# A change to a kernel

A Trainium2 kernel in raw Bass. Each change is traced through the code before it is run; then its result is given, and at the end why.

## The inputs

From the reference program:

~~~python
D_MODEL = 1024
BATCH = 1
SEQ = 256
DEPTH = 2
HEAD_DIM = 64
DIL_GROUPS = ((128, 1), (512, 4), (2048, 16))
HEADS_PER_DIL_GROUP = 4
N_HEADS_A = HEADS_PER_DIL_GROUP * len(DIL_GROUPS)
N_HEADS_B = 6
N_HEADS_C = 6
N_HEADS = N_HEADS_A + N_HEADS_B + N_HEADS_C
MIX_WIDTH = N_HEADS * HEAD_DIM
WIDTH_A = HEADS_PER_DIL_GROUP * HEAD_DIM
WIDTH_B = N_HEADS_B * HEAD_DIM
WIDTH_C = N_HEADS_C * HEAD_DIM
ROPE_DIM = HEAD_DIM // 4
ROPE_THETA = 500000.0
MOBA_BLOCK = 256
MOBA_TOPK = 3
MOBA_QCHUNK = 32
SB_QBLOCK = 128
D_FF = 4 * D_MODEL
N_BRANCHES = 3
NORM_EPS = 1e-6
IN_COLS = 3 * MIX_WIDTH + N_BRANCHES * D_MODEL
GRID_W = 64
CTX_LEN = 256
MIX_WIDTH_2 = D_MODEL
GROUP_WIDTH = MIX_WIDTH_2 // 2
N_Q_HEADS = GROUP_WIDTH // HEAD_DIM
N_KV_HEADS = N_Q_HEADS // 4
KV_WIDTH = N_KV_HEADS * HEAD_DIM
HYENA_WIDTH = GROUP_WIDTH
HYENA_ORDER = 2
HYENA_SHORT_CONV = 3
HYENA_EMB = 33
HYENA_HIDDEN = 64
HYENA_DECAY_TARGET = 1e-2
HYENA_SHORT_DECAY_PCT = 0.3
Q_BLOCK = 128
def setup_inputs(seed=0):
    out = dict(first_inputs(seed))
    for name, value in second_inputs(seed + 1).items():
        if name != "x":
            out[name + "_2"] = value
    return out
def setup_inputs(seed=0):
    import zlib
    import numpy as np
    out = dict(_drawn_inputs(seed))
    spreads = {}
    factors = {'glob_q_norm_2': 8.0,
     'glob_k_norm_2': 8.0,
     'hy_conv_b_2': 2.932,
     'win_q_norm_2': 8.0,
     'win_k_norm_2': 8.0,
     'win_sink_2': 8.0,
     'nat_q_norm_2': 8.0,
     'nat_k_norm_2': 8.0,
     'nat_rpb_2': 36.111}
    for name, (base, spread) in spreads.items():
        noise = np.random.default_rng([zlib.crc32(name.encode()), seed]).standard_normal(out[name].shape)
        drawn = base * np.exp(spread * noise) if base else spread * noise
        out[name] = jnp.asarray(drawn.astype(out[name].dtype))
    for name, factor in factors.items():
        out[name] = (out[name] * factor).astype(out[name].dtype)
    return out
~~~

## The kernel

This version passes the check below. Parts that the changes do not touch are left out, as marked.

~~~python
import math
from contextlib import ExitStack
import numpy as np
import concourse.bass as bass
from concourse import mybir
F32 = mybir.dt.float32
F32R = mybir.dt.float32r
ACT = mybir.ActivationFunctionType
ALU = mybir.AluOpType
AX_X = mybir.AxisListType.X
P = 128
SEQ = 256
D = 1024
KD = D // P
TILES = SEQ // P
DH = 64
SCALE = DH ** -0.5
# ... lines 18 to 21 left out
MIX = HEADS * DH
# ... lines 23 to 33 left out
GW = QH * DH
# ... lines 35 to 59 left out
def constants():
    f = np.float32
    i = np.arange(P)
    c = {"ident": np.eye(P, dtype=f)}
# ... lines 64 to 104 left out
    tt = np.linspace(0.0, 1.0, SEQ, dtype=f)[:, None]
# ... lines 106 to 109 left out
    c["positions"] = np.ascontiguousarray(np.concatenate([tt, np.cos(a), -np.sin(a)], 1).astype(f).T[:, taps_at])
    deltas = np.linspace(math.log(1e-2) / 1.5, math.log(1e-2) / 0.3, HY, dtype=f)
    decay = np.exp((-tt * np.abs(deltas)).astype(f)).astype(f)
# ... lines 113 to 138 left out
class Signal:
# ... lines 140 to 145 left out
    def by(self, *key):
        self.count += 1
        assert self.value[key] == self.count, (self.sem, key)
        return self.sem, self.count
# ... lines 150 to 158 left out
    def settle(self):
        self.eng.wait_ge(*self.last)
def two_blocks(nc, A, C, out):
    ctx = ExitStack()
    with ctx:
        def sb(name, shape):
            return ctx.enter_context(nc.sbuf_tensor(name, shape, F32))
        def sem(name):
            return ctx.enter_context(nc.semaphore(name))
        raw = sb("raw", [P, SLOTS, HALF])
        w_high = ctx.enter_context(nc.sbuf_tensor("w_high", [P, SPLITS, QUARTER], F32R))
        w_low = ctx.enter_context(nc.sbuf_tensor("w_low", [P, SPLITS, QUARTER], F32R))
        X = sb("X", [P, T4, D])
        ident = sb("ident", [P, P])
        ones = sb("ones", [P, P])
        rope_a = sb("rope_a", [P, TILES, ROPE])
        g_cols = sb("g_cols", [P, 3, LAYERS, KD])
        final_cols = sb("final_cols", [P, KD])
        stat = sb("stat", [P, 4, 4, 2])
        spread = sb("spread", [P, P])
        nstat = sb("nstat", [P, 4, T4 * QH])
        small = sb("small", [P, 64])
        rope_b = sb("rope_b", [P, TILES, DH])
        eps_col = sb("eps_col", [P, 2])
        ada_t = sb("ada_t", [P, LAYERS, ADA, 2])
        ada_bias = sb("ada_bias", [P, LAYERS, ADA])
        gain = sb("gain", [P, KD, 2])
        cond = sb("cond", [P, KD, 32])
        cond_e = sb("cond_e", [P, KD, 2])
        sink = sb("sink", [P, QH])
        sink_neg = sb("sink_neg", [P, QH])
        head_gain = sb("head_gain", [P, 6, DH])
        conv_w = sb("conv_w", [P, 4, HY_CH])
        hid = sb("hid", [P, 8])
        hidden_out = sb("hidden_out", [P, SEQ])
        hy_cols = sb("hy_cols", [P, 5, 4])
        arena_cols = 30720
        arena_at = (nc.sbuf_base + 31) // 32 * 32
        arena = sb("arena", [P, arena_cols])
        scores_cols, acts_cols = 4 * 768, 4 * KD * SEQ
        acts_r = nc.alloc_sbuf_tensor_at("acts_r", [P, acts_cols], F32R, offset=arena_at + 4 * scores_cols)
        hidden_r = nc.alloc_sbuf_tensor_at("hidden_r", [P, 2 * FF // P * SEQ], F32R,
                                           offset=arena_at + 4 * (scores_cols + acts_cols))
        keys_r = nc.alloc_sbuf_tensor_at("keys_r", [P, 2 * D], F32R, offset=arena_at + 4 * 28 * D)
        rel_rows = nc.dram_tensor("rel_rows", (GRID_W, QH * REL_R, GRID_W), F32, kind="Internal").ap()
        def carve(at, *shape, of=arena, start=0):
            n = int(np.prod(shape))
            assert at[0] + n <= arena_cols, (at[0] + n)
            v = of[:, at[0] - start:at[0] - start + n]
            at[0] += n
            if len(shape) == 2:
                v = v.rearrange("p (a b) -> p a b", a=shape[0])
            elif len(shape) == 3:
                v = v.rearrange("p (a b c) -> p a b c", a=shape[0], b=shape[1])
            elif len(shape) == 4:
                v = v.rearrange("p (a b c d) -> p a b c d", a=shape[0], b=shape[1], c=shape[2])
            return v
        at = [0]
# ... lines 217 to 229 left out
        at = [qkv_at + 2 * FF // P * SEQ]
        mask_a = carve(at, G_A, SEQ)
        mask_b = carve(at, SEQ)
        mask_c = carve(at, 3, P)
        tri = carve(at, P)
        up_tmp = carve([0], 2, 2, 512)
        gates = carve([qkv_at], TILES, 3, D)
        uT = carve([qkv_at], 2, FF // P, SEQ, of=hidden_r, start=qkv_at)
        xn1 = carve([qT_at], TILES, D)
        rope_tmp = carve([qT_at + 4 * D], 4, TILES, ROT, ROPE // 2)
        merged = carve([qT_at + 2 * D], TILES, D)
        gated = carve([qT_at + 4 * D], 2, 512)
        final_g = carve([27 * D], D)
        final_g2 = carve([28 * D], D)
        assert 27 * D == qkv_at + 2 * FF // P * SEQ
        qkT_end = qT_at + 2 * MIX // P * SEQ
        spread1 = carve([qkT_end], SEQ)
        PT[0] = carve([qkT_end + SEQ], 768)
        assert qkT_end + SEQ + 768 <= 27 * D
        xn_ctx = carve([0], TILES, D)
# ... lines 250 to 255 stand in the diff
        hT2 = carve(at, 2, KD, N4, of=acts_r, start=base)
        q_at = at[0]
        q2 = carve(at, T4, GW)
        kv2 = carve(at, T4, 2 * KVH * DH)
        k2d = carve([at[0]], T4, KVH, 2 * DH)
        qT2 = carve(at, 2, QH // 2, N4, of=hidden_r, start=qkv_at)
        uc_at = at[0]
        uc = carve(at, HY_CH, N4)
        ag_at = at[0]
        ag = carve(at, 4, N4)
        hg = carve(at, 4, N4)
        assert at[0] == 28 * D
        kT2 = carve([at[0]], 2, KVH, N4, of=keys_r, start=at[0])
        at[0] += D
        at[0] += D
        S4 = carve([0], 4, N4)
        PT2 = carve([4 * N4], 2, N4)
        o2T = carve([q_at], QH // 2, N4)
        oT2 = ag
        xn2 = carve([uc_at], T4, D)
        mod_tmp = carve([uc_at + 4 * D], 2, N4)
        at = [base]
# ... lines 278 to 287 left out
        at = [29 * D]
# ... lines 289 to 295 left out
        assert q_at + 3 * D == 14336 and uc_at == 18432
# ... lines 297 to 306 left out
        at = [base + 8 * D]
        wq_at = at[0]
        wq = carve(at, TILES, GW)
        nq = carve(at, TILES, GW)
        kv3 = carve(at, T4, 2 * KVH * DH)
        k3d = carve(at, T4, KVH, 2 * DH)
        nk_at = at[0]
        nk = carve(at, T4, GW)
        nv = carve(at, T4, GW)
        in_acts = lambda n, *shape: carve([n], *shape, of=acts_r, start=base)
        in_hidden = lambda n, *shape: carve([n], *shape, of=hidden_r, start=qkv_at)
        assert at[0] == 19 * D and nk_at == 15 * D
        wqT = in_hidden(19 * D, QH // 2, SEQ), in_hidden(14 * D, QH // 2, SEQ)
        wkT = in_acts(base + 6144, KVH, N4), in_acts(base + 7168, KVH, N4)
        nkT = in_acts(base + 4096, QH // 2, N4), in_hidden(20 * D, QH // 2, N4)
        nqT = in_hidden(22 * D, QH // 2, SEQ), in_hidden(23 * D, QH // 2, SEQ)
        at[0] = 24 * D
        wgT = carve([wq_at + 1024], 4, SEQ)
        ngT = carve([nk_at + 1024], 4, SEQ)
        gate_b1 = carve(at, 1, D)
        bias_at = at[0]
        rel_bias = carve(at, TILES, QH, SEQ)
# ... lines 329 to 334 stand in the diff
        yT3r = in_acts(base + 4096, 2, 4, SEQ)
        xn3 = carve([bias_at], T4, D)
        hT3x = carve([base], 2, KD, SEQ, of=acts_r, start=base)
        hT3c = carve([20 * D], 2, KD, SEQ, of=hidden_r, start=qkv_at)
        mod_tmp3 = carve([wq_at], 2, N4)
        banks = [ctx.enter_context(nc.psum_tensor(f"bank{b}", [P, 512], F32)) for b in range(BANKS)]
        bank_filled = [sem(f"bank_filled{b}") for b in range(BANKS)]
        bank_emptied = [sem(f"bank_emptied{b}") for b in range(BANKS)]
        half_loaded = [sem(f"half_loaded{s}") for s in range(SLOTS)]
        high_ready = sem("high_ready")
        split_ready = sem("split_ready")
        gates_split = sem("gates_split")
        quarter_used = sem("quarter_used")
        high_taken = sem("high_taken")
        x_loaded = sem("x_loaded")
        context_loaded = sem("context_loaded")
        ident_loaded = sem("ident_loaded")
        first_gain_loaded = sem("first_gain_loaded")
        x_left_loaded = sem("x_left_loaded")
        first_quarter_loaded = sem("first_quarter_loaded")
# ... lines 355 to 388 left out
        pair_inverted = Signal(sem("pair_inverted"), soft_pairs + [(l, i) for l in (2, 3) for i in range(len(units_of_block2(l - 2)) // 2)])
# ... lines 390 to 438 left out
        assert PAIRS == len(units_of_block2(1)) // 2
# ... lines 440 to 454 left out
        def filled(*key):
            b, n = number[key]
            return bank_filled[b], n + 1
# ... lines 458 to 490 left out
        def _(pe):
            mm, tr = nc.tensor.matmul, nc.tensor.transpose
# ... lines 493 to 501 left out
            def close_bank(ins, *key):
                ins.then_inc(filled(*key)[0], 1)
                counts["order"] += 1
                position[key] = counts["order"]
# ... lines 506 to 519 left out
            def product(o, left, right, start, stop):
                (lh, ll), (rh, rl) = left, right
                mm(o, lh, rh, start=start, stop=False)
                mm(o, lh, rl, start=False, stop=False)
                return mm(o, ll, rh, start=False, stop=stop)
            def tiles_of(x, width=P):
                return lambda k, t: (x[:, 0, k, t * P:(t + 1) * P], x[:, 1, k, t * P:(t + 1) * P])
            def norm_transposes(n, scales, x0, tiles, per_bank):
                pe.wait_ge(*scales_ready.at(n))
                for b in range(KD // per_bank):
                    o = open_bank("hT", n, b)
                    for kk in range(per_bank):
                        k = b * per_bank + kk
                        for t in range(tiles):
                            c = (kk * tiles + t) * P
                            ins = mm(o[:, c:c + P], X[:, x0 + t, k * P:(k + 1) * P], scales[:, t, 0:P], start=True, stop=True)
                    close_bank(ins, "hT", n, b)
            def x_transposes(n, banks_of, *added):
                for group in added:
                    pe.wait_ge(*emptied(*group))
                for b in banks_of:
                    o = open_bank("hT", n, b)
                    for kk in range(2):
                        k = 2 * b + kk
                        for t in range(TILES):
                            c = (kk * TILES + t) * P
                            ins = tr(o[:, c:c + P], X[:, t, k * P:(k + 1) * P], ident[:, :])
                    close_bank(ins, "hT", n, b)
            def tokens_by_features(slab, name, acts, tiles, width=512, among=ANY_BANK, ready=None, during=None, apart=False,
# ... lines 549 to 556 left out
                for k, t in order:
# ... lines 558 to 568 left out
                    if k == KD - 1:
                        close_bank(ins, *group, t)
# ... lines 571 to 575 left out
            def run(steps):
                for _ in steps:
                    pass
# ... lines 579 to 583 left out
            def ada_group():
# ... lines 585 to 589 left out
                for h in range(2):
# ... lines 591 to 593 left out
                    for j in range(4):
                        ins = mm(o[32 * j:32 * (j + 1), :], cond[:, 4 * h + j, :], w[:, j, :], start=h == 0, stop=h == 1)
                    half_used[n] = filled("ada", g)
                close_bank(ins, "ada", g)
            def ada_turn():
# ... lines 599 to 602 left out
                for f in range(4):
                    ins = tr(o[:, f * P:(f + 1) * P], ada_rows[:, f * P:(f + 1) * P], ident[:, :])
                close_bank(ins, "adaT", g)
            def hidden_product(n):
# ... lines 607 to 613 left out
                close_bank(mm(o[0:(HID, P)[n], 0:SEQ], w, x, start=True, stop=True), "f", n)
# ... lines 615 to 620 left out
            for l in range(LAYERS):
# ... lines 622 to 629 left out
                for c in range(9):
# ... lines 631 to 640 left out
                    for _ in range(4):
# ... lines 642 to 646 left out
                        for m in range(4):
                            ch, tt = 2 * b + m // 2, m % 2
                            ins = tr(o[:, m * P:(m + 1) * P], qkv[:, j, tt, ch * P:(ch + 1) * P], ident[:, :])
                        close_bank(ins, *key)
# ... lines 651 to 655 left out
                def head(j, h, cols):
                    half = DH * (h % 2)
                    return qkT[half:half + DH, j, h // 2, cols]
# ... lines 659 to 666 left out
                def scores(i):
# ... lines 668 to 670 left out
                    if kind == "A" and t:
# ... lines 672 to 674 left out
                        ins = mm(third[:, SEQ:2 * SEQ], head(0, hd, slice(P, SEQ)), head(1, hd, keys), start=True, stop=True)
                        ins.then_inc(third_scored.by(l, i)[0], 1)
                    o = [open_bank("s", l, i, side, among=ATTENTION_BANKS) for side in range(2)]
                    if kind == "A":
                        span = (t + 1) * P
                        for g in range(G_A - t):
                            for side in range(2):
                                hd = g * N_A + 2 * p + side
                                ins = mm(o[side][:, g * span:(g + 1) * span], head(0, hd, slice(t * P, (t + 1) * P)),
                                         head(1, hd, slice(0, span)), start=True, stop=True)
                                if g == G_A - t - 1:
                                    close_bank(ins, "s", l, i, side)
                        if t:
                            hd = 2 * N_A + 2 * p
                            pe.wait_ge(*third_scored.at(l, i))
                            ins = mm(third[:, 0:SEQ], head(0, hd, slice(P, SEQ)), head(1, hd, keys), start=True, stop=True)
                            close_bank(ins, "s2", l, i)
                    elif kind == "B":
                        for tt in range(TILES):
                            for side in range(2):
                                hd = 12 + 2 * p + side
                                ins = mm(o[side][:, tt * P:tt * P + (tt + 1) * P], head(0, hd, slice(tt * P, (tt + 1) * P)),
                                         head(1, hd, slice(0, (tt + 1) * P)), start=True, stop=True)
                                if tt:
                                    close_bank(ins, "s", l, i, side)
                    else:
                        for kt in range(TILES):
                            for side in range(2):
                                hd = ROT + 2 * p + side
                                ins = mm(o[side][:, kt * SEQ:SEQ + kt * P], head(1, hd, slice(kt * P, (kt + 1) * P)),
                                         head(0, hd, slice(kt * P, SEQ)), start=True, stop=True)
                                if kt:
                                    close_bank(ins, "s", l, i, side)
                def second(i):
                    kind, p, t = U[i]
                    if kind == "C":
                        for side in range(2):
# ... lines 712 to 714 left out
                            mm(o[:, 0:SEQ], tri, sp[:, 0:SEQ], start=True, stop=False)
                            mm(o[:, P:SEQ], ones[:, :], sp[:, SEQ:SEQ + P], start=False, stop=True)
                            ins = mm(o[:, SEQ:SEQ + P], tri, sp[:, SEQ:SEQ + P], start=True, stop=True)
                            close_bank(ins, "p", l, i, side)
                        return
                    blocks = blocks_of_pair(kind, t)
                    for side in range(2):
                        pe.wait_ge(*probs_ready.at(l, i, side))
                        o = open_bank("p", l, i, side, among=ATTENTION_BANKS)
                        for b in range(min(4, blocks)):
                            ins = tr(o[:, b * P:(b + 1) * P], S[:, i % 2, side, b * P:(b + 1) * P], ident[:, :])
                        close_bank(ins, "p", l, i, side)
                    if blocks > 4:
                        o = open_bank("p", l, i, 2, among=ATTENTION_BANKS)
                        for side in range(2):
                            for b in range(4, blocks):
                                at_b = (2 * side + b - 4) * P
                                ins = tr(o[:, at_b:at_b + P], S[:, i % 2, side, b * P:(b + 1) * P], ident[:, :])
                        close_bank(ins, "p", l, i, 2)
                def values(i):
                    kind, p, t = U[i]
                    v = lambda hd, jt: qkv[:, 2, jt, hd * DH:(hd + 1) * DH]
# ... lines 737 to 740 left out
                        for side in range(2):
                            pe.wait_ge(*stick_weights.at(l, i, side))
                    else:
                        for b in range(3 if blocks > 4 else 2):
                            pe.wait_ge(*emptied("p", l, i, b))
                        pe.wait_ge(*pair_inverted.at(l, i))
                    o = open_bank("o", l, i, among=ATTENTION_BANKS)
                    half = [o[side * DH:(side + 1) * DH, :] for side in range(2)]
                    if kind == "A":
                        for b in range(blocks):
                            g, jt = b // (t + 1), b % (t + 1)
                            for side in range(2):
                                mm(half[side][:, 0:P], v(g * N_A + 2 * p + side, jt), PT[side][:, b * P:(b + 1) * P],
                                   start=b == 0, stop=b == blocks - 1)
                    else:
                        first = 12 if kind == "B" else ROT
                        for jt in range(TILES):
                            for side in range(2):
                                ins = mm(half[side][:, jt * P:SEQ], v(first + 2 * p + side, jt), PT[side][:, jt * SEQ:SEQ + jt * P],
                                         start=jt == 0, stop=jt == 1)
# ... lines 761 to 769 stand in the diff
                for i in range(len(U) + 1):
                    ended_in[(l, "at")] = []
                    if i < len(U):
                        scores(i)
                    advance(filler, 4)
                    if i:
                        second(i - 1)
                    advance(filler, 4)
                    if i:
                        values(i - 1)
                    advance(filler, 0 if i < len(U) else 1000)
                    ended_in[(l, i)] = ended_in[(l, "at")]
                ada_group()
                kinds_k = (range(0, 2), range(2, 5), range(5, 8))
                def turn_merged(c):
                    pe.wait_ge(*merged_ready.at(l, c))
                    for b in range(2 * c, 2 * c + 2):
                        o = open_bank("mT", l, b)
                        for m in range(4):
                            k, t = 2 * b + m // 2, m % 2
                            ins = tr(o[:, m * P:(m + 1) * P], merged[:, t, k * P:(k + 1) * P], ident[:, :])
                        close_bank(ins, "mT", l, b)
# ... lines 792 to 797 left out
                for c in range(2):
                    for k in range(KD):
# ... lines 800 to 807 left out
                        for t in range(TILES):
# ... lines 809 to 813 left out
                            if end:
                                close_bank(ins, *group)
# ... lines 816 to 826 left out
                for m in range(16):
# ... lines 828 to 832 left out
                    for j in range(2):
# ... lines 834 to 840 left out
                        if j:
                            close_bank(ins, "up", l, m)
                        end_quarter(key, ins, *(("up", l, m) if j else ()))
                for c in range(2):
                    for t in range(TILES):
                        open_bank("down", l, t, c)
                    for k in range(FF // P):
# ... lines 848 to 858 left out
                        for t in range(TILES):
                            group = ("down", l, t, c)
                            ins = product(bank(*group)[:, :], tiles_of(uT)(k, t), (wh[:, k % 2, :], wl[:, k % 2, :]), k == 0, k == FF // P - 1)
                            if k == FF // P - 1:
                                close_bank(ins, *group)
                        if k % 2:
                            end_quarter(key, ins, *(group if k == FF // P - 1 else ()))
            def gate_rows(l, sequences):
                pe.wait_ge(*ada_ready.at(l))
                for s in range(sequences):
                    for c in range(2):
                        o = open_bank("gateB", l, s, c, among=HYENA_BANKS if l else ANY_BANK)
                        for k in range(4):
                            gate = ada_t[:, l, 2 * KD + 4 * c + k, s:s + 1].to_broadcast([P, P])
                            ins = mm(o[:, k * P:(k + 1) * P], gate, ident[:, :], start=True, stop=True)
                        close_bank(ins, "gateB", l, s, c)
# ... lines 875 to 880 left out
            def feature_groups(l, j, n):
                for c in range(4):
# ... lines 883 to 886 left out
                    for k in range(KD):
                        ins = product(o[:, 0:n], (wh[:, k, :], wl[:, k, :]), (rows[:, 0, k, 0:n], rows[:, 1, k, 0:n]),
                                      k == 0, k == KD - 1)
                        if k == KD - 1:
                            close_bank(ins, *group)
# ... lines 892 to 894 left out
            def turn_heads(l, j, src, chunks, tiles, per_bank, only=None, among=ANY_BANK):
                pe.wait_ge(*heads_ready.at(l, j))
                for b in range(chunks // per_bank) if only is None else (only,):
                    o = open_bank("heads", l, j, b, among=among)
                    for m in range(per_bank):
                        for t in range(tiles):
                            ins = tr(o[:, (m * tiles + t) * P:(m * tiles + t + 1) * P], src(b * per_bank + m, t), ident[:, :])
                    close_bank(ins, "heads", l, j, b)
# ... lines 903 to 914 left out
            def attention2(l, filler, per_pair):
                U = units_of_block2(l)
                def scores(i):
# ... lines 918 to 929 left out
                    for n, (qp, kp) in enumerate(((0, 0), (1, 0), (0, 1))):
                        for side in range(2):
                            rows = slice(DH * side, DH * (side + 1))
# ... lines 933 to 938 left out
                            ins = mm(o[side][:, 0:N4 - first], q[rows, h // 2, t * P:(t + 1) * P], k[rows, first:N4],
                                     start=n == 0, stop=n == 2)
                            if n == 2:
                                close_bank(ins, "s", 2 + l, u + side)
# ... lines 943 to 945 left out
                def second(u):
                    pe.wait_ge(*probs_at(2 + l, u))
                    o = open_bank("p", 2 + l, u, 0, among=ATTENTION_BANKS)
                    for n, _ in enumerate(blocks_of(u)):
                        ins = tr(o[:, n * P:(n + 1) * P], S4[:, u % 4, n * P:(n + 1) * P], ident[:, :])
                    close_bank(ins, "p", 2 + l, u, 0)
                def values(i):
                    u = 2 * i
                    kind = U[u][0]
                    if i == 0 or U[u - 1][0] != kind:
                        for tt in range(T4):
                            pe.wait_ge(*emptied("in2", l, {"G": 1, "W": 1, "N": 4}[kind], tt))
                    for side in range(2):
                        pe.wait_ge(*emptied("p", 2 + l, u + side, 0))
                    pe.wait_ge(*pair_inverted.at(2 + l, i))
                    o = open_bank("o", 2 + l, i, among=ATTENTION_BANKS)
                    blocks = blocks_of(u)
                    for n, b in enumerate(blocks):
                        for side in range(2):
                            h = U[u + side][1]
                            if kind == "G":
                                v = kv2[:, b, (KVH + h // 4) * DH:(KVH + h // 4 + 1) * DH]
                            elif kind == "W":
                                v = kv3[:, b, (KVH + h // 4) * DH:(KVH + h // 4 + 1) * DH]
# ... lines 970 to 979 stand in the diff
                        scores(i)
                    if i:
                        second(2 * i - 2)
                        second(2 * i - 1)
                    if i in late_heads[l]:
                        turn_late_heads(l, *late_heads[l][i])
                    advance(filler, per_pair if i < PAIRS else 1000)
                    if i:
                        values(i - 1)
                    ended_in[(2 + l, i)] = ended_in[(2 + l, "at")]
            def out2(l, tiles, first, second, ready=None):
                acts = lambda k, t: tiles_of(first)(k, t) if k < 4 else tiles_of(second)(k - 4, t)
                for c in range(2):
                    run(tokens_by_features(("out2", l, c), "out2", acts, tiles, ready=None if c else ready, apart=l == c == 1))
            def part_of_tiles(slab, name, acts, tiles, ready=None, during=None, steps=range(KD), among=ANY_BANK):
                for k in steps:
                    key = slab + (k // 4, k // 2 % 2)
                    if k % 2 == 0:
                        wh, wl = (w.rearrange("p (k n) -> p k n", k=2) for w in split(*key))
                    if during:
# ... lines 1000 to 1002 left out
                    for t in tiles:
# ... lines 1004 to 1007 left out
                        if k == KD - 1:
                            close_bank(ins, *group)
# ... lines 1010 to 1023 left out
            assert ada_turned[0] == ADA_GROUPS
# ... lines 1025 to 1035 left out
            def taps_products(od):
                for odd in (1, 0):
                    for t in (0, 1):
                        o = open_bank("tap", od, odd, t)
                        ins = mm(o[:, :], hidden[1][:, t * P:(t + 1) * P], w3[2 * od + odd], start=True, stop=True)
                        close_bank(ins, "tap", od, odd, t)
            def energy_product(od):
                pe.wait_ge(*(squares_summed_1, 1) if od else taps_summed.at(0))
                o = open_bank("energy", od)
                for c in range(4):
                    ins = mm(o[:, c:c + 1], squares[od][:, 0, c * P:(c + 1) * P], ones[:, 0:1], start=True, stop=True)
                close_bank(ins, "energy", od)
            def delta_rows(od):
                pe.wait_ge(*emptied("energy", od))
                o = open_bank("delta", od)
                for c in range(4):
                    ins = mm(o[0:1, c * P:(c + 1) * P], hy_delta[:, c:c + 1], ident[:, :], start=True, stop=True)
                close_bank(ins, "delta", od)
            def filter_spectra(od, which, t):
                pe.wait_ge(*(emptied("tap", od, which, t) if which or t else emptied("delta", od)))
                o = open_bank("spec", od, which, t)
                ins = mm(o[:, :], turns_filter[:, which, t, :], all_taps[od][:, which, t, :], start=True, stop=True)
                close_bank(ins, "spec", od, which, t)
            def turn_z():
                for c in range(4):
                    o = open_bank("zg", c)
                    for s in range(2):
                        for odd in range(2):
                            n = (2 * s + odd) * P
                            ins = tr(o[:, n:n + P], folded[c][:, odd, s, :], ident[:, :])
                    close_bank(ins, "zg", c)
            def turn_gate():
                for c in range(4):
                    pe.wait_ge(gate_scaled, c + 1)
                    o = open_bank("zg", 4 + c)
                    for s in range(2):
                        for odd in range(2):
                            n = (2 * s + odd) * P
                            ins = tr(o[:, n:n + P], folded[4 + c][:, odd, s, :], ident[:, :])
                    close_bank(ins, "zg", 4 + c)
            def transform(od, s):
                for c in range(4):
                    pe.wait_ge(*(z_ready.at(s) if od else emptied("zg", c)))
                for m in range(2):
                    for odd in range(2):
                        o = open_bank("zf", od, s, m, odd, among=HYENA_BANKS if od else ANY_BANK)
                        turn = turns_ahead[:, odd, m, :]
                        close_bank(mm(o[:, :], turn, Z[:, s, odd, :], start=True, stop=True), "zf", od, s, m, odd)
            def transform_back(s):
                pe.wait_ge(*spectrum_ready.at(0, s, 1))
                for odd in range(2):
                    o = open_bank("z1", s, odd)
                    for m in range(2):
                        ins = mm(o[:, :], turns_back[:, odd, m, :], Y[s][:, 2 * m + odd, :], start=m == 0, stop=m == 1)
                    close_bank(ins, "z1", s, odd)
            def features_back(s):
                pe.wait_ge(*spectrum_ready.at(1, s, 1))
                for c2 in range(2):
                    o = open_bank("y2", s, c2, among=HYENA_BANKS)
                    for odd in range(2):
                        for cc in range(2):
                            c, n = 2 * c2 + cc, (2 * odd + cc) * P
                            for m in range(2):
                                ins = mm(o[:, n:n + P], Y[s][:, 2 * m + odd, c * P:(c + 1) * P], turns_back[:, odd, m, :],
                                         start=m == 0, stop=m == 1)
                    close_bank(ins, "y2", s, c2)
# ... lines 1102 to 1163 left out
        def _(act):
# ... lines 1165 to 1224 left out
            for l in range(LAYERS):
# ... lines 1226 to 1246 left out
                if l == 0:
                    act.wait_ge(cond_loaded, 2 * 16)
                    run(A_(cond_e[:, :, :], cond[:, :, 0:2], ACT.Exp, scale=-1.0), cond_exp.by(0))
# ... lines 1250 to 1277 left out
                def exponents_of(i):
                    kind, p, t = U[i]
                    for side in range(2):
                        st = stat[:, (2 * i + side) % 4, :, :]
# ... lines 1282 to 1292 left out
                        if kind == "A":
                            w = blocks_of_pair(kind, t) * P
                            run(A_(s[:, 0:w], s[:, 0:w], ACT.Exp, bias=st[:, 1, 0:1], scale=SCALE, accum_out=st[:, 2, 0:1]),
                                probs_ready.by(l, i, side))
                        else:
                            for tt in range(TILES):
                                x = s[:, tt * P:tt * P + (tt + 1) * P]
                                run(A_(x, x, ACT.Exp, bias=st[:, 1, tt:tt + 1], scale=SCALE, accum_out=st[:, 2, tt:tt + 1]),
                                    probs_ready.by(l, i, side) if tt else None)
# ... lines 1302 to 1397 left out
            def copy_and_square(dst, l, j, t, n):
# ... lines 1399 to 1402 left out
                w = n if j in (0, 3) else KVH * DH
                at = squares_at[l, j] + t * w
                run(A_(arena[:, at:at + w], bank(*key)[:, 0:w], ACT.Square), emptied(*key))
            def heads_rsqrt(l, j, n):
                act.wait_ge(*heads_squared.at(l, j))
                run(A_(nstat[:, 1, 0:n], nstat[:, 0, 0:n], ACT.Ln, bias=eps_col[:, 0:1], scale=1.0 / DH))
# ... lines 1409 to 1444 left out
            def attention2(l):
# ... lines 1446 to 1451 left out
                for i in range(PAIRS + 1):
# ... lines 1453 to 1458 left out
                    for u in (2 * i, 2 * i + 1) if i < PAIRS else ():
                        kind, h, t = U[u]
                        n = SEQ if kind == "G" and t >= TILES else N4
                        st = stat[:, u % 4, :, :]
# ... lines 1463 to 1465 left out
                        if kind == "W":
                            run(A_(st[:, 2, 1:2], sink[:, h:h + 1], ACT.Exp, bias=st[:, 1, 0:1]))
                        src = bank("s", 2, u)[:, 0:n] if kind == "G" else S4[:, u % 4, 0:n]
                        run(A_(S4[:, u % 4, 0:n], src, ACT.Exp, bias=st[:, 1, 0:1], scale=SCALE, accum_out=st[:, 2, 0:1]),
# ... lines 1470 to 1489 left out
            for t in range(T4):
                copy_and_square(kv2[:, t, :], 0, 1, t, 2 * KVH * DH)
# ... lines 1492 to 1565 left out
            for t in range(T4):
                copy_and_square(kv3[:, t, :], 1, 1, t, 2 * KVH * DH)
# ... lines 1568 to 1588 left out
        def _(dve):
# ... lines 1590 to 1598 left out
            def norm_finish(n, tiles, xn, x0=0, also=None):
# ... lines 1600 to 1611 left out
                for tt in range(tiles):
                    run(V.tensor_scalar(xn[:, tt, 0:P], ident[:, :], nstat[:, 2, x0 + tt:x0 + tt + 1], None, ALU.mult),
                        scales_ready.by(n) if tt == tiles - 1 else None)
# ... lines 1615 to 1646 left out
            def modulation(l):
                run.settle()
                b = ada_bias[:, l, :].unsqueeze(2).to_broadcast([P, ADA, 2])
# ... lines 1650 to 1653 left out
                g = g_cols[:, 2, l, :].unsqueeze(2).to_broadcast([P, KD, 2])
# ... lines 1655 to 1692 left out
            for l in range(LAYERS):
# ... lines 1694 to 1705 left out
                for j in range(2):
# ... lines 1707 to 1718 left out
                    for t in range(TILES):
                        hd = qkv[:, j, t, 0:ROT * DH].rearrange("p (h d) -> p h d", h=ROT)
                        x1, x2 = hd[:, :, 0:h3], hd[:, :, h3:ROPE]
                        cos = rope_a[:, t, 0:h3].unsqueeze(1).to_broadcast([P, ROT, h3])
                        sin = rope_a[:, t, h3:ROPE].unsqueeze(1).to_broadcast([P, ROT, h3])
# ... lines 1724 to 1741 left out
                def condition():
# ... lines 1743 to 1745 left out
                    run(V.reciprocal(cond_e[:, :, :], cond_e[:, :, :]))
                    run.settle()
                    run(V.tensor_tensor(cond[:, :, 0:2], cond[:, :, 0:2], cond_e[:, :, :], ALU.mult), cond_ready_s.by("done"))
# ... lines 1749 to 1753 left out
                def maximum(i):
                    kind, p, t = U[i]
                    st = stat[:, 2 * i % 4:2 * i % 4 + 2, :, :]
                    if i >= 2:
                        scores_free(i - 2)
                    for side in range(2):
# ... lines 1760 to 1764 left out
                        elif kind == "A":
                            n, w = G_A - t, (t + 1) * P
                            run(V.tensor_tensor_reduce(s[:, 0:n * w].rearrange("p (g n) -> p g n", g=n),
                                                       b[:, 0:n * w].rearrange("p (g n) -> p g n", g=n),
                                                       mask_a[:, 0:n, SEQ - w:SEQ], 1.0, -3e38, ALU.add, ALU.max, st[:, side, 0, 0:1]),
                                emptied("s", l, i, side))
                        else:
                            for tt in range(TILES):
                                at_t, w = tt * P, (tt + 1) * P
                                run(V.tensor_tensor_reduce(s[:, at_t:at_t + w], b[:, at_t:at_t + w], mask_b[:, SEQ - w:SEQ],
                                                           1.0, -3e38, ALU.add, ALU.max, st[:, side, 0, tt:tt + 1]),
                                    emptied("s", l, i, side) if tt else None)
                    if kind == "A" and t:
                        dve.wait_ge(*filled("s2", l, i))
                        for side in range(2):
                            run(V.tensor_tensor_reduce(S[:, i % 2, side, 512:768], bank("s2", l, i)[:, side * SEQ:(side + 1) * SEQ], mask_a[:, 2, :],
                                                       1.0, -3e38, ALU.add, ALU.max, st[:, side, 0, 1:2]),
                                emptied("s2", l, i) if side else None)
                        run.settle()
                        run(V.tensor_tensor(st[:, :, 0, 0:1], st[:, :, 0, 0:1], st[:, :, 0, 1:2], ALU.max))
                    if kind != "C":
                        n = 1 if kind == "A" else 2
                        run.settle()
                        run(V.tensor_scalar(st[:, :, 1, 0:n], st[:, :, 0, 0:n], -SCALE, None, ALU.mult), bias_ready.by(l, i))
# ... lines 1789 to 1791 left out
                        for side in range(2):
                            s, b = S[:, i % 2, side, :], bank("p", l, i, side)
                            dve.wait_ge(*filled("p", l, i, side))
                            run(V.tensor_tensor(s[:, 384:768], s[:, 0:384], b[:, 0:384], ALU.subtract), emptied("p", l, i, side))
                        return
                    n = min(4, blocks_of_pair(kind, t)) * P
                    if i:
                        dve.wait_ge(*filled("o", l, i - 1))
                    dve.wait_ge(*filled("p", l, i, 1))
                    run(V.tensor_copy(PT[1][:, 0:n], bank("p", l, i, 1)[:, 0:n]), emptied("p", l, i, 1))
                def stick_sums(i):
                    if U[i][0] == "C":
                        for side in range(2):
                            s = S[:, i % 2, side, :]
                            dve.wait_ge(*softplus_part.at(l, i, side))
                            run(V.scalar_tensor_tensor(out=s[:, 384:768], in0=s[:, 0:384], scalar=0.0, in1=s[:, 384:768],
                                                       op0=ALU.max, op1=ALU.add), stick_summed.by(l, i, side))
                def invert_sums(i):
                    kind, p, t = U[i]
                    if kind != "C":
                        n = 1 if kind == "A" else 2
# ... lines 1813 to 1819 stand in the diff
                        o = bank("o", l, i)
                        n = (1 if kind == "A" else 2) * P
                        dst = o_feat[:, p, t * P:(t + 1) * P] if kind == "A" else o_feat[:, 2 + p, :]
                        dve.wait_ge(*sum_spread.at(l, i))
                        run(V.tensor_tensor(dst, o[:, 0:n], spread1[:, 0:n], ALU.mult), emptied("o", l, i))
                def take_heads_low(br):
                    k = slice(*((0, 2), (2, 5), (5, 8))[br])
                    take_low(oT, (slice(None), k), o_feat[:, k, :], heads_split.by(l, br), "oT", l, br)
                floored, exponents = [], []
                def gate_floor(key):
                    _, _, c, t = key
                    n = len(floored)
                    floored.append(gates[:, t, (c - 9) // 2, (c - 9) % 2 * 512:((c - 9) % 2 + 1) * 512])
                    splits.due(*key)
                    dve.wait_ge(*gate_sized.at(l, n))
                    run(V.tensor_scalar(floored[n], bank(*key)[:, :], nstat[:, 2, t:t + 1], 0.0, ALU.mult, ALU.min), emptied(*key))
                def gate_exponents():
                    run.settle()
                    while len(exponents) < len(floored):
                        n = len(exponents)
# ... lines 1840 to 1955 left out
            token_rstd, sums = nstat[:, 2, 0:TILES], nstat[:, 0, 8:8 + TILES]
            for n in range(2):
                run(V.tensor_tensor(sums, sums, token_rstd, ALU.mult), gained_sum.by(5) if n else None)
                run.settle()
            def heads_norm(l, j, x, tiles, heads, g, rope, dup, ready, dues=()):
# ... lines 1961 to 1970 left out
                sq = arena[:, at:at + n * DH]
# ... lines 1972 to 1975 left out
                run(V.tensor_reduce(nstat[:, 0, 0:n], sq.rearrange("p (a d) -> p a d", d=DH), AX_X, ALU.add), heads_squared.by(l, j))
# ... lines 1977 to 1979 left out
                run(V.tensor_scalar(v, v, 1.0 / DH, EPS, ALU.mult, ALU.add))
# ... lines 1981 to 1984 left out
                for t in range(tiles):
                    r = y[:, t * heads:(t + 1) * heads].unsqueeze(2).to_broadcast([P, heads, DH])
# ... lines 1987 to 1989 left out
                if g is not None:
                    gb = head_gain[:, g, :].unsqueeze(1).to_broadcast([P, heads, DH])
# ... lines 1992 to 1995 left out
                if rope:
                    hd = DH // 2
                    for t in range(TILES):
                        x0, x1 = x3[:, t, :, 0:DH:2], x3[:, t, :, 1:DH:2]
                        cos = rope_b[:, t, 0:hd].unsqueeze(1).to_broadcast([P, heads, hd])
                        sin = rope_b[:, t, hd:DH].unsqueeze(1).to_broadcast([P, heads, hd])
# ... lines 2002 to 2013 left out
                if dup is not None:
                    for half in range(2):
                        ins = V.tensor_copy(dup.rearrange("p t h (a d) -> p t h a d", a=2)[:, :, :, half, :], x3)
                        run(ins, heads_ready.by(l, j) if half else None)
# ... lines 2018 to 2055 left out
            def attention2(l):
                U = units_of_block2(l)
                def maximum(u):
                    kind, h, t = U[u]
                    st = stat[:, u % 4, :, :]
# ... lines 2061 to 2066 left out
                    if kind == "G":
                        run(V.tensor_reduce(st[:, 0, 0:1], b[:, 0:n], AX_X, ALU.max))
                        run.settle()
                        run(V.tensor_scalar(st[:, 1, 0:1], st[:, 0, 0:1], -SCALE, None, ALU.mult), bias_ready.by(2 + l, u))
                        return
                    m = mask_w[:, t, :] if kind == "W" else rel_bias[:, t, h, :]
                    run(V.tensor_tensor_reduce(S4[:, u % 4, 0:SEQ], b[:, 0:SEQ], m, 1.0, -3e38, ALU.add, ALU.max, st[:, 0, 0:1]))
                    run(V.tensor_tensor_reduce(S4[:, u % 4, SEQ:N4], b[:, SEQ:N4], no_mask, 1.0, -3e38, ALU.add, ALU.max,
                                               st[:, 0, 1:2]), emptied("s", 2 + l, u))
                    run.settle()
                    run(V.tensor_reduce(st[:, 1, 1:2], st[:, 0, 0:2], AX_X, ALU.max))
                    run.settle()
                    if kind == "W":
                        run(V.tensor_scalar(st[:, 1, 0:1], st[:, 1, 1:2], -SCALE, sink_neg[:, h:h + 1], ALU.mult, ALU.min),
                            bias_ready.by(2 + l, u))
                    else:
                        run(V.tensor_scalar(st[:, 1, 0:1], st[:, 1, 1:2], -SCALE, None, ALU.mult), bias_ready.by(2 + l, u))
                def invert_sums(i):
                    st = stat[:, 2 * i % 4:2 * i % 4 + 2, :, :]
                    sums = st[:, :, 2, 0:1]
                    for u in (2 * i, 2 * i + 1):
                        dve.wait_ge(*probs_at(2 + l, u))
                    if U[2 * i][0] == "W":
# ... lines 2090 to 2096 stand in the diff
                    dst = {"G": o2T, "W": o3T, "N": y3T}[kind][:, h // 2, t * P:(t + 1) * P]
                    dve.wait_ge(*sum_spread.at(2 + l, i))
                    run(V.tensor_tensor(dst, o[:, 0:P], spread[:, :], ALU.mult), emptied("o", 2 + l, i))
                def finish_gates(i):
                    if l == 0:
                        for key in ended_in[(2, i - 1)] if i else ended_in[(2, "before")][1:]:
                            take_features(0, key)
                        return
                    for key in ended_in[(3, i - 2)] if i >= 2 else ():
                        silu_finish(1, key)
                for i in range(PAIRS + 2):
                    if l == 0 and i == 14:
                        dve.wait_ge(rows_folded, 8)
                    if 1 <= i <= PAIRS:
                        invert_sums(i - 1)
                    if i - 1 in late_heads[l]:
                        take_head_low(l, *late_heads[l][i - 1])
                    if i < PAIRS:
                        maximum(2 * i)
                        maximum(2 * i + 1)
# ... lines 2117 to 2157 left out
            heads_norm(0, 1, kv2[:, :, 0:KVH * DH], T4, KVH, 1, True, k2d, [("in2", 0, 1, t) for t in range(T4)])
# ... lines 2159 to 2205 left out
            def twice(x):
                return x.unsqueeze(1).to_broadcast([P, 2, HY])
# ... lines 2208 to 2280 left out
            heads_norm(1, 1, kv3[:, :, 0:KVH * DH], T4, KVH, 3, True, k3d, [("in2", 1, 1, t) for t in range(T4)],
# ... lines 2282 to 2298 left out
        def _(pool):
            run = Steps(pool, pool_step)
            G = nc.gpsimd
            G.memset(cond[:, :, :], 0.0).then_inc(cond_zeroed, 1)
# ... lines 2303 to 2334 left out
            assert len(loads) == LATE, len(loads)
            pool.wait_ge(*qk_roped.at(0, 1))
            with nc.allow_non_contiguous_dma("small vectors, once"):
                pool.wait_ge(cond_zeroed, 1)
                pool.dma_start(cond[:, :, 0], A["c_2"][0].rearrange("(k p) -> p k", p=P)).then_inc(cond_loaded, 16)
                pool.dma_start(cond[:, :, 1], A["c_ctx_2"].rearrange("(k p) -> p k", p=P)).then_inc(cond_loaded, 16)
# ... lines 2341 to 2415 left out
            for t in range(TILES):
                for h in range(QH):
                    b = rel_bias[:, t, h, :].rearrange("p (r c) -> p r c", r=ROWS)
                    ins = G.tensor_tensor(b, b, mask_n.unsqueeze(1).to_broadcast([P, ROWS, GRID_W]), ALU.add)
# ... lines 2420 to 2433 left out
        def _(sp):
            x_rows = A["x"][0].rearrange("(t p) n -> p t n", p=P)
            sp.dma_start(ident[:, :], C["ident"]).then_inc(ident_loaded, 16)
# ... lines 2437 to 2439 left out
            assert len(masks) == MASKS, len(masks)
# ... lines 2441 to 2510 left out
~~~

## The check

Each version is built for the chip and then run in the instruction-level simulator with its race detector on. The run must end, and the outputs must be finite and agree with the reference within bounds. A version can fail by a data race, a semaphore race, a deadlock, NaN or inf, wrong values, a read of memory that it has not written, or a refusal by the build. The simulator fills memory that was never written with NaN and refuses most reads of bytes that still belong to an earlier tile.

## Change 1, to the kernel above

~~~diff
--- before.py
+++ after.py
@@ -250,6 +250,7 @@
         ctx_tmp = carve([2 * D], 2, SEQ)
         assert qT_at + 2 * MIX // P * SEQ <= qkv_at + 2 * FF // P * SEQ
         gate_log = carve(at, 2, 512)
+        inverses1 = carve(at, TILES, P)
         rel_pad = carve([at[0] - 2 * GRID_W], 2 * GRID_W)
         rel_toep = carve([qT_at + 2 * D], GRID_W, GRID_W)
         at = [base]
@@ -329,6 +330,8 @@
         mask_w = carve(at, TILES, SEQ)
         mask_n = carve(at, GRID_W)
         no_mask = carve(at, SEQ)
+        inverses2 = carve(at, P)
+        assert 29 * D + 960 - SEQ <= bias_at + 4 * D + 1024 - 192
         o3T = carve([wq_at], QH // 2, SEQ)
         y3T = carve([nk_at], QH // 2, SEQ)
         oT3r = in_acts(base + 6144, 2, 4, SEQ)
@@ -761,9 +764,7 @@
                     if kind != "C":
                         n = 1 if kind == "A" else 2
                         for tt in range(n):
-                            for side in range(2):
-                                inverse = stat[:, (2 * i + side) % 4, 3, tt:tt + 1].to_broadcast([P, DH])
-                                ins = mm(half[side][:, (n + tt) * P:(n + tt + 1) * P], inverse, ident[:, :], start=True, stop=True)
+                            ins = mm(o[:, (n + tt) * P:(n + tt + 1) * P], inverses1[:, tt, :], ident[:, :], start=True, stop=True)
                     close_bank(ins, "o", l, i)
                 U = pairs_of_block1()
                 filler = gate_groups()
@@ -970,10 +971,7 @@
                             else:
                                 v = nv[:, b, h * DH:(h + 1) * DH]
                             mm(o[side * DH:(side + 1) * DH, 0:P], v, PT2[:, side, n * P:(n + 1) * P], start=n == 0, stop=n == len(blocks) - 1)
-                    for side in range(2):
-                        inverse = stat[:, (u + side) % 4, 3, 1:2].to_broadcast([P, DH])
-                        ins = mm(o[side * DH:(side + 1) * DH, P:2 * P], inverse, ident[:, :], start=True, stop=True)
-                    close_bank(ins, "o", 2 + l, i)
+                    close_bank(mm(o[:, P:2 * P], inverses2, ident[:, :], start=True, stop=True), "o", 2 + l, i)
                 for i in range(PAIRS + 1):
                     ended_in[(2 + l, "at")] = []
                     if i < PAIRS:
@@ -1813,7 +1811,12 @@
                         st = stat[:, 2 * i % 4:2 * i % 4 + 2, :, :]
                         for side in range(2):
                             dve.wait_ge(*probs_ready.at(l, i, side))
-                        run(V.reciprocal(st[:, :, 3, 0:n], st[:, :, 2, 0:n]), pair_inverted.by(l, i))
+                        run(V.reciprocal(st[:, :, 3, 0:n], st[:, :, 2, 0:n]))
+                        run.settle()
+                        if i:
+                            dve.wait_ge(*filled("o", l, i - 1))
+                        run(V.tensor_copy(inverses1[:, 0:n, :].rearrange("p t (s d) -> p s t d", s=2),
+                                          st[:, :, 3, 0:n].unsqueeze(3).to_broadcast([P, 2, n, DH])), pair_inverted.by(l, i))
                 def take_values(i):
                     kind, p, t = U[i]
                     if kind != "C":
@@ -2090,7 +2093,12 @@
                         sums = st[:, :, 3, 0:1]
                         run(V.tensor_reduce(sums, st[:, :, 2, 0:2], AX_X, ALU.add))
                         run.settle()
-                    run(V.reciprocal(st[:, :, 3, 1:2], sums), pair_inverted.by(2 + l, i))
+                    run(V.reciprocal(st[:, :, 3, 1:2], sums))
+                    run.settle()
+                    if i:
+                        dve.wait_ge(*filled("o", 2 + l, i - 1))
+                    run(V.tensor_copy(inverses2.rearrange("p (s d) -> p s d", s=2), st[:, :, 3, 1:2].to_broadcast([P, 2, DH])),
+                        pair_inverted.by(2 + l, i))
                 def take_values(i):
                     kind, h, t = U[2 * i]
                     o = bank("o", 2 + l, i)
~~~

### Trace

1. The diff, in order.
   - Block 1 layout: `inverses1 = carve(at, TILES, P)`, 256 columns of `arena`, taken after `gate_log`. `rel_pad`, placed relative to `at[0]`, moves up by 256.
   - Late layout: `inverses2 = carve(at, P)`, 128 columns after `no_mask`, plus an assert.
   - PE block 1 `values`: two 64-column broadcast matmuls per `tt` become one with `inverses1[:, tt, :]` as stationary operand, into the "o" bank.
   - PE block 2 `values`: the same with `inverses2`, columns P:2P.
   - DVE block 1 `invert_sums`: the reciprocal loses its signal. A settle, a wait on `filled("o", l, i - 1)` and a copy into `inverses1` follow, and the copy carries `pair_inverted`.
   - DVE block 2 `invert_sums`: the same into `inverses2`.

2. Space for `inverses1`. From 27*D = 27648, `mask_a` takes 3*256 = 768, `mask_b` 256, `mask_c` 384 and `tri` 128, giving 29184. `gate_log` takes 1024, to 30208. `inverses1` is 30208..30464. `arena_cols` is 30720, so `carve`'s assert holds. The allocation of `arena` itself does not grow.

3. `rel_pad` now starts at 30464 - 128 = 30336, in the `tt` = 1 half of `inverses1`. It formerly covered the end of `gate_log`. Its writer and reader are in omitted lines, so whether its new place meets an attention write is undecided, and nothing rests on it.

4. Space for `inverses2`. `at[0] = 24 * D` = 24576. `gate_b1` ends at 25600 (`bias_at`), `rel_bias` 2*8*256 ends at 29696, `mask_w` 30208, `mask_n` 30272, `no_mask` 30528, and `inverses2` is 30528..30656. This fits in 30720. The new assert reads 29696 + 960 - 256 = 30400 <= 25600 + 4096 + 1024 - 192 = 30528, which is true. The build gets past both.

5. The PE hunks. The formula is lhsT.T @ rhs, with lhsT = `inverses1[:, tt, :]` [128 tokens, 128] and rhs = `ident`. Output row m, column t is inverse[t, m], where m < 64 is side 0 and m >= 64 side 1. That equals the two half matmuls. In block 2, columns P:2P take `inverses2` the same way. On the has_written bits, the Trainium skill's PSUM page says `first_mm` clears bits and not data; the value sums in columns 0:n*P are already complete when the new matmul starts, as they were before. Values unchanged.

6. The DVE operands. `inverses1[:, 0:n, :]` rearranged to p s t d is [128, 2, n, 64]; the source `st[:, :, 3, 0:n].unsqueeze(3)` is [128, 2, n, 1], broadcast to [128, 2, n, 64]. Block 2 has `st[:, :, 3, 1:2]` [128, 2, 1] to [128, 2, 64]. Both are SBUF to SBUF, one input, shapes equal. `run.settle()` waits for the reciprocal's completion, so the vector read after write is covered.

7. Could a second write of `inverses1` meet the matmul that reads the previous contents? For i = 1, the DVE waits on `filled("o", l, 0)`. `close_bank` attaches that increment to the last matmul of `values(0)`, which is the inverse matmul. PE matmuls complete in program order, so the read is over. i = 0 has no wait, and its earlier readers belong to a previous layer, behind later phases. The write to read direction goes through `pair_inverted`, now on the copy. Closed.

8. Could the new wait hang? In block 2 the PE runs scores(i), second(i-1), values(i-1). At DVE step i+1, `invert_sums(i)` needs `filled("o", 2+l, i-1)`. `values(i-1)` needs `pair_inverted(i-1)`, given at DVE step i, and the "p" banks emptied for pair i-1. None of these requires `invert_sums(i)` in the printed lines. In block 1 the passing code already has `dve.wait_ge(*filled("o", l, i - 1))` before copying `PT[1]` of unit i, so that wait is only moved earlier. The loop that orders it is omitted, but no cycle shows.

9. Who else owns columns 30528..30656 while `attention2` runs? `attention2` is used for l = 0 and l = 1, and the new copy has no condition on l. In the layer 0 layout, `assert at[0] == 28 * D` precedes `kT2 = carve([at[0]], 2, KVH, N4, of=keys_r, start=at[0])`. KVH = 8 // 4 = 2 and N4 = 512, so `kT2` has 2048 columns, 28672..30720. `keys_r` is allocated at `arena_at + 4 * 28 * D` with 2*D columns: the same bytes.
   The sizes check: `q_at` = 11264, plus 2048 + 1024 + 4096 gives `uc_at` = 18432, as asserted; 18432 + 6144 + 2048 + 2048 = 28672.

10. Offset inside `kT2`: 30528 - 28672 = 1856 = 1024 + 512 + 320. `inverses2` therefore covers the low part of key head 1, tokens 320..447. `mask_w`, `no_mask` and their neighbours share this region too, but they serve layer 1; `inverses2` is the one written by layer 0's attention.

11. Are those bytes live? The score loop runs `((0, 0), (1, 0), (0, 1))` for (qp, kp) and reads `k[rows, first:N4]`. The third product reads the low keys. For context queries n = SEQ, so `first` is 256, and for the others the range is the full 512; both contain 320..447. Values use `KVH + h // 4`, so heads 4..7 use key head 1: half of the 16 pairs. The lines binding `k` to `kT2` are omitted, but it is the only transposed key buffer of the G layout.

12. Ordering, pair by pair. The PE issues scores(i+1) before values(i), and only values(i) waits for `pair_inverted.at(2 + l, i)`. The DVE writes `inverses2` for pair i after the probabilities of pair i and `filled("o", 2+l, i-1)`; the latter follows scores(i) on the PE but not scores(i+1). Thus the write for i and the `kT2` reads of scores(i+1) have no wait either way. With i = 0 the write waits only for probabilities of units 0 and 1. With i = 7 the write can meet scores(8), and with i = 14, scores(15). Whatever the head order, eight pairs read key head 1, so at least seven have a predecessor whose write is unordered with them.

13. The data is damaged as well: after one such copy the low key residuals are softmax inverses, and later scores add q times that number, so finite wrong outputs would follow. The detector should meet the unordered write and read first, inside layer 0 attention.

14. Forecast: the arithmetic, shapes and signals of the rewrite hold, but `inverses2` sits on live `kT2` bytes in block 2's first layer. The race is expected on every schedule where pairs follow each other, ahead of wrong values. The residual doubt is the omitted binding of `k`.

Verdict before the run: it fails with a data race (chance of passing: 7 in 100).

### Result

The version read memory that it had not written, or went out of bounds.

~~~text
RuntimeError: Attempt to read data for sbuf tensor keys_r_51 (id: 36) accessed memory that's potentially conflicting with
  - arena (line 165, 
~~~

## Trying a fix

Steps 9 to 12 found this fault. The message, cut after `arena (line 165, `, names a read of `keys_r`, the tensor under `kT2`, on bytes that conflict with `arena`, through which `inverses2` is carved. The repair can supply 128 columns that are dead throughout block 2's attention: `cond` qualifies once every "ada" product is complete.

~~~diff
--- before.py
+++ after.py
@@ -184,5 +184,7 @@
         ada_bias = sb("ada_bias", [P, LAYERS, ADA])
         gain = sb("gain", [P, KD, 2])
-        cond = sb("cond", [P, KD, 32])
+        cond_cols = sb("cond_cols", [P, KD * 32])
+        cond = cond_cols[:, 0:KD * 32].rearrange("p (k n) -> p k n", k=KD)
+        inverses2 = cond_cols[:, 0:P]
         cond_e = sb("cond_e", [P, KD, 2])
         sink = sb("sink", [P, QH])
@@ -251,6 +253,6 @@
         assert qT_at + 2 * MIX // P * SEQ <= qkv_at + 2 * FF // P * SEQ
         gate_log = carve(at, 2, 512)
+        rel_pad = carve([at[0] - 2 * GRID_W], 2 * GRID_W)
         inverses1 = carve(at, TILES, P)
-        rel_pad = carve([at[0] - 2 * GRID_W], 2 * GRID_W)
         rel_toep = carve([qT_at + 2 * D], GRID_W, GRID_W)
         at = [base]
@@ -331,6 +333,4 @@
         mask_n = carve(at, GRID_W)
         no_mask = carve(at, SEQ)
-        inverses2 = carve(at, P)
-        assert 29 * D + 960 - SEQ <= bias_at + 4 * D + 1024 - 192
         o3T = carve([wq_at], QH // 2, SEQ)
         y3T = carve([nk_at], QH // 2, SEQ)
~~~

`cond` keeps its 256 columns, so the space total is unchanged, and `kT2` is no longer written through `arena`. `assert ada_turned[0] == ADA_GROUPS` stands before block 2's attention products, so the PE has finished with `cond` before the probabilities that the first copy waits for. `rel_pad` returns to its old address. The risks are an unprinted late reader of `cond`, and a left-out layout from `29 * D` that may meet `inverses1`. Chance of passing: 77 in 100.

The patched version passed the check.

The run confirms the three hunks together, in the simulator; the patched version was not run on a chip. The patch cures the fault: `inverses2` leaves `arena`, and both halves of the change stay. That no left-out line reads `cond` during block 2's attention was a guess at left-out code, and the PE assert shows only that the "ada" groups were turned.

## Why change 1 failed

The check states the deciding rule: most reads of bytes that still belong to an earlier tile are refused. Before the change, no printed line of `attention2` wrote `kT2`'s columns under the name `arena` while layer 0's scores read them. The new `assert` compares positions inside `arena` and never mentions `keys_r`.

A chip would be harmed too, by the code's addresses: low key parts would be replaced by softmax inverses, giving wrong scores.

The trace in hindsight. Steps 9 to 11 reached the cause; their numbers recount correctly. Step 13 went wrong: "The detector should meet the unordered write and read first". Step 9 had already found one range under two names, and the check refuses most reads of bytes that still belong to an earlier tile. A wait between the copy and the read would not have made that read legal, so the refused read should have ranked above the data race.

Step 14's "expected on every schedule" also leaves out that the refused read can end the run first. A later read of overwritten keys follows from program progress: the write for pair 0 precedes `values(0)` through `pair_inverted`, and later scores come after that on the PE.

`inverses1` also lies inside the `keys_r` range, at 30208 to 30464, and stays there in the patched version. It is written in block 1, before `kT2` is filled for block 2.

To carry over. When a new buffer is carved from an arena that has overlapping allocations under other names, compare its columns with each alias that is live at any time when the new buffer is. If a later read that is ordered after the new buffer's write goes through the other name before those bytes are written again under that name, expect this simulator's ownership refusal for most such reads.
